# A change to a kernel

A Trainium2 kernel in raw Bass. Each change is traced through the code before it is run; then its result is given, and at the end why.

## The inputs

From the reference program:

~~~python
D_MODEL = 1024
BATCH = 1
SEQ = 256
DEPTH = 2
DEC_BATCH = 1
DEC_SEQ = 64
PAST_LEN = 128
CHUNK = 64
H_A = 4
DK_A = 128
DV_A = 128
CONV_W = 4
H_B = 4
DH_B = 64
BAND_CHUNKS = 8
REL_CLIP = 128
H_C = 4
DK_C = 64
DV_C = 64
ROPE_BASE = 10000.0
D_FF = 2816
EPS = 1e-6
NEG_INF = -1e30
MIX_A = H_A * DV_A
MIX_B = H_B * DH_B
MIX_C = H_C * DV_C
MIX = MIX_A + MIX_B + MIX_C
CONV_DIM = 2 * H_A * DK_A + H_A * DV_A
BAND = BAND_CHUNKS * CHUNK
IN_SIZES = (CONV_DIM, MIX_A, H_A, H_A, MIX_B, MIX_B, MIX_B, H_C * DK_C, H_C * DK_C, MIX_C, MIX_C)
IN_COLS = sum(IN_SIZES)
kernel_name = "hybrid_streaming_encoder_step"
_drawn_inputs = setup_inputs
def setup_inputs(seed: int = 0) -> dict:
    key = jax.random.key(seed)
    ks = jax.random.split(key, 32)
    f32 = jnp.float32
    nrm = lambda k, shape, scale: jax.random.normal(k, shape, f32) * scale
    band_len = min(BAND, PAST_LEN)
    dt = jnp.exp(jax.random.uniform(ks[20], (DEPTH, H_A), f32, math.log(1e-3), math.log(1e-1)))
    return {
        "x_prompt": nrm(ks[0], (BATCH, SEQ, D_MODEL), 1.0),
        "x_sample": nrm(ks[1], (DEC_BATCH, DEC_SEQ, D_MODEL), 1.0),
        "state_gdn": nrm(ks[2], (DEPTH, DEC_BATCH, H_A, DK_A, DV_A), DK_A ** -0.5),
        "state_conv": nrm(ks[3], (DEPTH, DEC_BATCH, CONV_W - 1, CONV_DIM), 1.0),
        "cache_band_k": nrm(ks[4], (DEPTH, DEC_BATCH, band_len, H_B, DH_B), 1.0),
        "cache_band_v": nrm(ks[5], (DEPTH, DEC_BATCH, band_len, H_B, DH_B), 1.0),
        "state_ret": nrm(ks[6], (DEPTH, DEC_BATCH, H_C, DK_C, DV_C), 0.5),
        "norm_ffn1": 1.0 + nrm(ks[7], (DEPTH, D_MODEL), 0.02),
        "w_ffn1_gate": nrm(ks[8], (DEPTH, D_MODEL, D_FF), D_MODEL ** -0.5),
        "w_ffn1_up": nrm(ks[9], (DEPTH, D_MODEL, D_FF), D_MODEL ** -0.5),
        "w_ffn1_down": nrm(ks[10], (DEPTH, D_FF, D_MODEL), D_FF ** -0.5),
        "norm_mix": 1.0 + nrm(ks[11], (DEPTH, D_MODEL), 0.02),
        "w_in": nrm(ks[12], (DEPTH, D_MODEL, IN_COLS), D_MODEL ** -0.5),
        "conv_w": nrm(ks[13], (DEPTH, CONV_W, CONV_DIM), CONV_W ** -0.5),
        "a_log": jnp.log(jax.random.uniform(ks[14], (DEPTH, H_A), f32, 1.0, 16.0)),
        "dt_bias": dt + jnp.log(-jnp.expm1(-dt)),
        "gdn_norm": 1.0 + nrm(ks[15], (DEPTH, DV_A), 0.02),
        "rel_bias": nrm(ks[16], (DEPTH, H_B, 2 * REL_CLIP + 1), 0.1),
        "w_out": nrm(ks[17], (DEPTH, MIX, D_MODEL), MIX ** -0.5),
        "norm_ffn2": 1.0 + nrm(ks[18], (DEPTH, D_MODEL), 0.02),
        "w_ffn2_gate": nrm(ks[19], (DEPTH, D_MODEL, D_FF), D_MODEL ** -0.5),
        "w_ffn2_up": nrm(ks[21], (DEPTH, D_MODEL, D_FF), D_MODEL ** -0.5),
        "w_ffn2_down": nrm(ks[22], (DEPTH, D_FF, D_MODEL), D_FF ** -0.5),
        "norm_final": 1.0 + nrm(ks[23], (D_MODEL,), 0.02),
    }
def setup_inputs(seed=0):
    import zlib
    import numpy as np
    out = dict(_drawn_inputs(seed))
    spreads = {}
    factors = {'norm_ffn1': 3.756,
     'gdn_norm': 22.617,
     'rel_bias': 23.104,
     'norm_ffn2': 5.332,
     'norm_final': 8.48,
     'cache_band_k': 3.996,
     'cache_band_v': 3.036}
    for name, (base, spread) in spreads.items():
        noise = np.random.default_rng([zlib.crc32(name.encode()), seed]).standard_normal(out[name].shape)
        drawn = base * np.exp(spread * noise) if base else spread * noise
        out[name] = jnp.asarray(drawn.astype(out[name].dtype))
    for name, factor in factors.items():
        out[name] = (out[name] * factor).astype(out[name].dtype)
    return out
~~~

## The kernel

This version passes the check below. Parts that the changes do not touch are left out, as marked.

~~~python
from contextlib import ExitStack
import math
import numpy as np
import concourse.bass as bass
from concourse import mybir
F32 = mybir.dt.float32
F32R = mybir.dt.float32r
ACT = mybir.ActivationFunctionType
ALU = mybir.AluOpType
AX_X = mybir.AxisListType.X
P = 128
DEPTH, D_MODEL, D_FF = 2, 1024, 2816
SEQ, DEC = 256, 64
T = SEQ + DEC
PAST = 128
EPS = 1e-6
NEG = -1e30
KD = D_MODEL // P
KF = D_FF // P
NJ = KF // 2
H = 4
CONV_W, CONV_DIM = 4, 1536
CB = CONV_DIM // P
IN_COLS = 3848
TAIL0 = 2048
REL = 257
PAD = CONV_W - 1
UPW = PAD + SEQ + PAD + DEC
CW = UPW - PAD
TILES = [(0, 0, 128), (128, 128, 128), (256, 256 + PAD, 64)]
LN_EXP = "natural_log_exp_and_others"
RAW, SPLIT = 4, 2
SLOT = 2048
DOWN_K = KF // 2
U_FFN = 2 * NJ + 2 * KD
U_FFN1, U_IN, U_OUT, U_FFN2 = 0, U_FFN, U_FFN + 16, U_FFN + 20
UNITS = 2 * U_FFN + 20
assert UNITS % RAW == 0
R_F1, R_MIX, R_F2, R_CONV, R_GDN, R_STATE, R_FINAL = 0, 8, 16, 24, 72, 73, 109
NPAR = 117
BUFFERS = ("vb", "kt", "aT", "Vt", "U", "Us", "Vn", "Ysb", "lm")
PAR_LOADS = 8
FIRST_CONSTS = 2 * P + 2
IN_UNITS = ([("conv", i, 256 * i) for i in range(4)] + [("tail", 0, TAIL0)]
            + [("conv", i, 256 * i) for i in (4, 5)]
            + [("kb", 0, 2312), ("qb", 0, 2056), ("vb", 0, 2568), ("z", 0, 1536), ("z", 1, 1792),
               ("qc", 0, 2824), ("kc", 0, 3080), ("vc", 0, 3336), ("gc", 0, 3592)])
CONV_UNIT = [0, 1, 2, 3, 5, 6]
LEVELS = {t: [s for s in (2, 4, 8, 16, 32, 64) if s < L] for t, (_, _, L) in enumerate(TILES)}
def weave(a, b):
    out, done = [], 0
    for i, x in enumerate(a):
        out.append(x)
        while done < len(b) and done * len(a) < (i + 1) * len(b):
            out.append(b[done])
            done += 1
    return out + b[done:]
def unit_steps(*ns):
    steps = []
    for n in ns:
        steps += [("part", n, i) for i in range(2 if IN_UNITS[n][0] == "tail" else 4)]
        if n < 15:
            steps += [("hi", n + 2), ("lo", n + 2)]
        steps += [("out", n)]
    return steps
def mix_steps():
    def levels(t):
        return [[("Y", t, s), ("Z", t, s)] for s in LEVELS[t]]
# ... lines 69 to 86 left out
    z_unit, heads = unit_steps(11), []
# ... lines 88 to 99 left out
STEPS = mix_steps()
SPLIT_ORDER = (4, 5, 0, 1, 2, 3, 6, 7)
NO_BANK = ("hi", "lo", "part", "out", "conv", "silu", "sq", "exps", "gates", "zs", "gs", "split",
           "project")
PER_TILE = ("vt", "D", "Bb", "G", "QK", "kt", "T1", "Y", "Z", "kS", "vn", "o", "Su", "on", "btok", "ctok", "cqk", "oC",
            "R")
def small_uses():
    yield ("stat", 0)
    for s in STEPS:
        if s[0] == "Z":
            yield ("Zt",) + s[1:]
            if s[2] != LEVELS[s[1]][-1]:
                yield s
        elif s[0] not in NO_BANK:
            yield s
    yield ("stat", 1)
    yield ("stat", 2)
NORMED = [s for s in STEPS if s[0] in ("on", "cv")]
LEVEL_DONE = {s[1:]: i + 1 for i, s in enumerate(s for s in STEPS if s[0] == "Z" and s[2] != LEVELS[s[1]][-1])}
assert STEPS.index(("bkc",)) < min(STEPS.index(("kS", 2)), STEPS.index(("oC", 2)))
assert STEPS.index(("oB", H - 1)) < STEPS.index(("out", 12))
SQ0, SQ_OUT = (0, 12), 8
ADD0, ADD_OUT = (0, KD), KD - 2
STORES = 10
USE = {key: (i % 4, i // 4) for i, key in enumerate(small_uses())}
def constants():
    i = np.arange(P)
    f = np.float32
    parts = {}
# ... lines 129 to 131 left out
    parts["qscale"] = np.full((P, 1), -0.5 * math.log(128.0), f)
    parts["utri"] = (i[:, None] <= i[None, :]).astype(f)
    parts["future"] = np.where(i[:, None] <= i[None, :], 0, NEG).astype(f)
    for s in (1, 2, 4, 8, 16, 32, 64):
        j, q = i[:, None], i[None, :]
        parts[f"level{s}"] = ((j // (2 * s) == q // (2 * s)) & (j // s % 2 == 0) & (q // s % 2 == 1)).astype(f)
    rot = np.zeros((P, P), f)
    for m in range(P):
        if m % 64 < 32:
# ... lines 141 to 145 left out
    half = 32
# ... lines 147 to 157 left out
    for L in (128, 64):
# ... lines 159 to 165 left out
def build(nc, x_prompt, x_sample, state_gdn, state_conv, cache_k, cache_v, state_ret, norm_ffn1, w_g1, w_u1, w_d1,
          norm_mix, w_in, conv_w, a_log, dt_bias, gdn_norm, rel_bias, w_out, norm_ffn2, w_g2, w_u2, w_d2,
          norm_final, consts, y_prompt, y_sample, p_gdn, p_conv, p_k, p_v, p_ret, s_gdn, s_conv, s_k, s_v, s_ret):
    _, CAT = constants()
    ctx = ExitStack()
    with ctx:
        def sb(name, shape, dt=F32):
            return ctx.enter_context(nc.sbuf_tensor(name, shape, dt))
        def sem(name):
            return ctx.enter_context(nc.semaphore(name))
        bias_copies = nc.dram_tensor("bias_copies", (P, H, 384), F32, kind="Internal")
# ... lines 177 to 195 left out
        with ExitStack() as ffn:
            act_hi = ffn.enter_context(nc.sbuf_tensor("act_hi", [P, KF, T], F32R))
            act_lo = ffn.enter_context(nc.sbuf_tensor("act_lo", [P, KF, T], F32R))
            gs = ffn.enter_context(nc.sbuf_tensor("gs", [P, 2, T], F32))
            prod = ffn.enter_context(nc.sbuf_tensor("prod", [P, 2, T], F32))
        with ExitStack() as ends:
            tok = ends.enter_context(nc.sbuf_tensor("tok", [P, 3, D_MODEL], F32))
            parrow = ends.enter_context(nc.sbuf_tensor("parrow", [NPAR, DEPTH, P], F32))
        with ExitStack() as shared:
            up = shared.enter_context(nc.sbuf_tensor("up", [P, 4, UPW], F32))
        with ExitStack() as shared:
            z = shared.enter_context(nc.sbuf_tensor("z", [P, 4, T], F32))
# ... lines 208 to 217 left out
        GX, AX, RX, G, BETA, ND, ED, NBE = range(8)
        rn = sb("rn", [P, 2, CW])
        edl = sb("edl", [P, 3, H])
        def square(buf, at=0, n=P):
            return buf.rearrange("p h l -> p (h l)")[:, at:at + H * n].rearrange("p (h l) -> p h l", h=H)
        B = []
        for t in range(2):
            names = "vb kt aT Vt U Us Vn" + (" Ysb lm" if t else "")
            B.append({n: sb(f"{n}{t}", [P, H, P])[:, :, :] for n in names.split()})
        B[0]["lm"], B[0]["Ysb"] = square(tmp[:, 0:4, :]), square(tmp[:, 0:4, :], H * P)
        half = H * DEC
        B.append(dict(U=square(B[1]["U"], 0, DEC), Us=square(B[1]["U"], half, DEC), Vn=square(B[1]["Us"], 0, DEC),
                      Ysb=square(B[1]["Us"], half, DEC), lm=square(B[1]["lm"], 0, DEC),
                      aT=square(B[1]["lm"], half, DEC), vb=B[1]["Vn"], kt=B[1]["Ysb"], Vt=square(rn[:, :, :], 0, DEC)))
        eD = square(tmp[:, 6:8, :])
        vn = B[0]["U"]
        osq, rno = (B[0][n].rearrange("p h l -> p (h l)") for n in ("Us", "Vn"))
# ... lines 235 to 247 left out
        psum = ctx.enter_context(nc.psum_tensor("psum", [P, 8, 512], F32))
        def C(name, rows=P, cols=None):
            at, n = CAT[name]
            return cst[0:rows, at:at + (cols or n)]
# ... lines 252 to 265 left out
        arrived = sem("arrived")
        names = ("gate_silu product act_hi_done act_lo_done x_updated sq_done squares_added rstd_done hf_done hh_done hl_done "
                 "unit_out conv_done last_kept pads_zero silu_done sq2_done rn_done qk_normed gates_in gates_act gates_done spread ed_done "
                 "eD_done lm_done tri_done level_done qs_done z_done gc_done gn_done gated maxima exps probs "
                 "rope_done upper_half qd_done oc_sq bias_masked opening act_step dve_step pool_step").split()
        S = {n: sem(n) for n in names}
        filled = [sem(f"filled{i}") for i in range(4)]
# ... lines 273 to 280 left out
        x_in = sem("x_in")
        def small(key):
            return psum[:, 4 + USE[key][0], :]
        def open_bank(pe, key):
            k, n = USE[key]
            if n:
                pe.wait_ge(drained[k], n)
        def fill(ins, key):
            ins.then_inc(filled[USE[key][0]], 1)
        def wait_filled(eng, key):
            k, n = USE[key]
            eng.wait_ge(filled[k], n + 1)
        def wait_drained(eng, key):
            k, n = USE[key]
            eng.wait_ge(drained[k], n + 1)
        class Engine:
            def __init__(self, eng, step):
                self.eng, self.step, self.counts = eng, step, {}
            def do(self, ins, name=None):
                name = name or self.step
                self.counts[name] = self.counts.get(name, 0) + 1
                ins.then_inc(S[name], 1)
                self.eng.wait_ge(S[name], self.counts[name])
            def drain(self, ins, key):
                k, n = USE[key]
                ins.then_inc(drained[k], 1)
                self.eng.wait_ge(drained[k], n + 1)
            def do_at(self, ins, s, value):
                ins.then_inc(s, 1)
                self.eng.wait_ge(s, value)
        def in_turn(eng, first, blocks, last, body):
            for n in range(first):
                body(n, 0)
            assert (blocks - first - last) % 2 == 0
            with eng.Fori(0, (blocks - first - last) // 2) as i:
                body(first, i)
                body(first + 1, i)
            for n in range(blocks - last, blocks):
                body(n, 0)
        def tap(b, j):
            return par[:, R_CONV + j * CB + b:R_CONV + j * CB + b + 1]
        block = ctx.enter_context(nc.Block())
        @block.sync
        def _(sp):
            def load(layer, u, i, src):
                sp.wait_ge(lo_done, layer * UNITS + 4 * i + u + 1)
                n = src.shape[1] * src.shape[2]
                dst = raw[:, u % RAW, 0:n].rearrange("p (k c) -> p k c", k=src.shape[1])
                sp.dma_start(dst, src).then_inc(landed[u % RAW], 16)
            def view(w, layer, row0, rows, col, cols):
                return w[bass.ds(layer, 1), row0:row0 + rows, bass.ds(col, cols)].rearrange(
                    "a (k p) c -> p (a k) c", p=P)
            def ffn_units(layer, u0, wg, wu, wd):
                def gate_up(j, i):
                    u = u0 + 2 * j
                    load(layer, u, i, view(wg, layer, 0, D_MODEL, (2 * i + j) * 256, 256))
                    load(layer, u + 1, i, view(wu, layer, 0, D_MODEL, (2 * i + j) * 256, 256))
                def down(b, i):
                    u = u0 + 2 * NJ + 2 * b
                    for r in range(2):
                        load(layer, u + r, i, view(wd, layer, r * DOWN_K * P, DOWN_K * P, (2 * i + b) * P, P))
                in_turn(sp, 1, NJ, 0, gate_up)
                in_turn(sp, 2, KD, 2, down)
# ... lines 344 to 354 left out
        def _(pool):
# ... lines 356 to 359 left out
            def idle(n):
                return pool.tensor_tensor(spare[:, n:n + 1], C("eps"), C("eps"), ALU.add)
            pool.wait_ge(first_load, 64)
            def low_parts(norm, me):
                for k in range(KD):
                    pool.wait_ge(S["hh_done"], norm * KD + k + 1)
                    me.do(pool.tensor_tensor(hl[:, k, :], tmp[:, k, 0:T], hh[:, k, :].bitcast(F32), ALU.subtract), "hl_done")
            def add_squares(f, me):
                def add(n, i):
                    if 0 < n < KD - 1:
                        pool.wait_ge(S["sq_done"], SQ0[f] + 2 * i + n + 1)
                        block = tmp[:, bass.ds(2 * i + n, 1), 0:T].rearrange("p a t -> p (a t)")
                        me.do_at(pool.tensor_tensor(tmp[:, 0, 0:T], tmp[:, 0, 0:T], block, ALU.add), S["squares_added"],
                                 ADD0[f] + 2 * i + n)
                in_turn(pool, 2, KD, 2, add)
            with pool.Fori(0, DEPTH) as layer:
# ... lines 376 to 382 left out
                for w, dst in ((a_log, ea), (dt_bias, dtb)):
                    pool.dma_start(dst[:, :], w[bass.ds(layer, 1)].to_broadcast([P, H])).then_inc(gate_loaded, 16)
                pool.dma_start(sS[:, :, :], state_gdn[bass.ds(layer, 1)].rearrange("a e h k v -> k (a e h) v")
                               ).then_inc(state_loaded, 16)
# ... lines 387 to 409 left out
                def store(dst, src):
                    nonlocal stores
                    pool.dma_start(dst, src).then_inc(stored, 16)
                    stores += 16
                one = bass.ds(layer, 1)
                for step in STEPS:
                    if step[0] == "D":
                        t = step[1]
                        L = TILES[t][2]
                        ug, bi = B[t]["Us"], B[t]["Vn"]
                        pool.wait_ge(S["gates_done"], 1)
                        if t == 2:
                            wait_drained(pool, ("Zt", 1, LEVELS[1][-1]))
                        for h in range(H):
                            me.do(pool.tensor_scalar(ug[0:L, h, 0:L], C("utri", L, L), gt[0:L, G, t, h:h + 1], None,
                                                     ALU.mult))
                            me.do(pool.tensor_scalar(bi[0:L, h, 0:L], C("ident", L, L), gt[0:L, BETA, t, h:h + 1],
                                                     None, ALU.mult), "spread" if h == H - 1 else None)
# ... lines 428 to 467 left out
            for t in range(3):
# ... lines 469 to 471 left out
                else:
                    pool.dma_start(y_sample[0], tok[0:DEC, 2, :]).then_inc(S["y_stored"], 16)
            pool.wait_ge(S["y_stored"], 48)
        @block.tensor
        def _(pe):
            def products(layer, u, i, nk, nb, hi, lo, banks, k0=0, start=True, stop=True, before=None):
                pe.wait_ge(lo_done, layer * UNITS + 4 * i + u + 1 + RAW)
                s, width = u % SPLIT, nb * P
# ... lines 480 to 490 left out
            def input_ready(norm):
                return lambda k: pe.wait_ge(S["hl_done"], norm * KD + k + 1)
            def ffn_products(layer, u0, f, norm):
                def gate_up(n, i):
                    u = u0 + 2 * n
                    if n:
                        pe.wait_ge(S["gate_silu"], NJ * f + 2 * i + n)
                    products(layer, u, i, KD, 2, hh, hl, (0, 1), before=None if n else input_ready(norm))
                    if n:
                        pe.wait_ge(S["product"], NJ * f + 2 * i + n)
                    products(layer, u + 1, i, KD, 2, hh, hl, (2, 3))
                def act_ready(k0):
                    return lambda k: pe.wait_ge(S["act_lo_done"], NJ * f + (k0 + k) // 2 + 1)
                def down(n, i):
                    u = u0 + 2 * NJ + 2 * n
                    if n == 0:
                        pe.wait_ge(S["gate_silu"], NJ * f + NJ)
                    if n >= 2:
                        pe.wait_ge(S["x_updated"], SQ0[f] + 2 * i + n - 1)
                    products(layer, u, i, DOWN_K, 1, act_hi, act_lo, (n % 2,), stop=False,
                             before=None if n else act_ready(0))
                    products(layer, u + 1, i, DOWN_K, 1, act_hi, act_lo, (n % 2,), k0=DOWN_K, start=False,
                             before=None if n else act_ready(DOWN_K))
# ... lines 514 to 520 left out
                fill(pe.matmul(small(stat)[:, 0:T], C("ones"), tmp[:, KD - 1, 0:T], start=False, stop=True), stat)
            def heads(key, L, width, lhs, rhs):
                bank = small(key)
                for h in range(H):
                    mm = pe.matmul(bank[0:L, h * width:(h + 1) * width], lhs(h), rhs(h), start=True, stop=True)
                fill(mm, key)
            def turn(out, src):
                n = src.shape[0]
                return pe.transpose(out, src, C("ident", n, n))
# ... lines 530 to 539 left out
            for n in range(DEPTH):
                turn(psum[:, 5 + n, 0:NPAR], parrow[:, n, :]).then_inc(par_turned, 1)
            with pe.Fori(0, DEPTH) as layer:
                pe.drain().then_inc(arrived, 1)
                pe.wait_ge(layer_open, layer + 1)
                ffn_products(layer, U_FFN1, 0, 0)
                for step in STEPS:
# ... lines 547 to 580 left out
                            mm.then_inc(unit_used, 1)
                    if kind in NO_BANK:
                        continue
                    if kind != "Z":
                        open_bank(pe, step)
                        bank = small(step)
                    if kind in PER_TILE:
                        c0, p0, L = TILES[t]
                        vb, kt, aT, Vt, U, Us, Vn, Ysb, lm = map(B[t].get, BUFFERS)
                        ug, bi = Us, Vn
                        q = lambda h: qkv[:, h, p0:p0 + L]
                        k = lambda h: qkv[:, H + h, p0:p0 + L]
                        state, rstate = (pS, pR) if t < 2 else (sS, sR)
# ... lines 594 to 630 left out
                    elif kind == "T1":
                        pe.wait_ge(S["tri_done"], t + 1)
                        for h in range(H):
                            mm = turn(bank[0:L, h * L:(h + 1) * L], Vt[0:L, h, 0:L])
                        fill(mm, step)
                    elif kind == "Y":
                        s = step[2]
                        if s == LEVELS[t][0]:
                            wait_drained(pe, ("T1", t))
                        else:
                            pe.wait_ge(S["level_done"], LEVEL_DONE[t, s // 2])
                            wait_drained(pe, ("Zt", t, s // 2))
                            wait_drained(pe, ("Z", t, s // 2))
                        heads(step, L, L, lambda h: Us[0:L, h, 0:L], lambda h: Vn[0:L, h, 0:L])
                    elif kind == "Z":
                        s = step[2]
                        wait_drained(pe, ("Y", t, s))
                        open_bank(pe, ("Zt", t, s))
                        heads(("Zt", t, s), L, L, lambda h: Ysb[0:L, h, 0:L], lambda h: Vt[0:L, h, 0:L])
                        if s != LEVELS[t][-1]:
                            open_bank(pe, step)
                            heads(step, L, L, lambda h: Vt[0:L, h, 0:L], lambda h: Ysb[0:L, h, 0:L])
                    elif kind == "kS":
                        heads(step, L, P, k, lambda h: state[:, h, :])
                    elif kind == "vn":
                        wait_drained(pe, ("Zt", t, LEVELS[t][-1]))
                        wait_drained(pe, ("kS", t) if t else ("vt", t))
                        heads(step, L, P, lambda h: Vt[0:L, h, 0:L], lambda h: vb[0:L, h, :])
                    elif kind == "o":
                        wait_drained(pe, ("vn", t))
                        if t:
                            pe.wait_ge(S["qs_done"], t)
                        for h in range(H):
                            if t:
# ... lines 665 to 668 left out
                    elif kind == "Su":
                        wait_drained(pe, ("kt", t))
                        heads(step, P, P, lambda h: kt[0:L, h, :], lambda h: vn[0:L, h, :])
                    elif kind == "on":
# ... lines 673 to 697 left out
                    elif kind == "pT":
                        pe.wait_ge(S["probs"], t + 1)
                        for n in range(3):
                            turn(bank[:, n * P:(n + 1) * P], prob[:, n * P:(n + 1) * P])
# ... lines 702 to 779 left out
        def _(act):
            A = act.activation
            def split_hi(layer, u, i=0, width=SLOT):
                act.wait_ge(landed[u % RAW], (layer * (UNITS // RAW) + i + u // RAW + 1) * 16)
                act.wait_ge(unit_used, layer * UNITS + 4 * i + u + 1)
                ins = A(whi[:, u % SPLIT, 0:width], raw[:, u % RAW, 0:width], ACT.Copy)
                ins.then_inc(hi_done, 1)
                act.wait_ge(hi_done, layer * UNITS + 4 * i + u + 1)
            def wait_products(layer, u, i=0):
                act.wait_ge(unit_used, layer * UNITS + 4 * i + u + 1 + SPLIT)
            def rsqrt(dst, src, scale, me, key, name, extra=0.0):
                me.drain(A(dst, src, ACT.Ln, bias=C("eps"), scale=scale), key)
                me.do(A(dst, dst, ACT.Exp, bias=extra, scale=-0.5), name)
            def ffn(layer, u0, f, norm, me):
                def gate_up(n, i):
                    u = u0 + 2 * n
                    at = bass.ds(2 * (2 * i + n), 2)
                    split_hi(layer, u + 1, i)
                    wait_products(layer, u, i)
                    if n:
                        act.wait_ge(S["product"], NJ * f + 2 * i + n)
                    me.do_at(A(gs[:, :, :], psum[:, 0:2, 0:T], ACT.Silu), S["gate_silu"], NJ * f + 2 * i + n + 1)
                    split_hi(layer, u + 2, i)
                    act.wait_ge(S["product"], NJ * f + 2 * i + n + 1)
                    me.do_at(A(act_hi[:, at, :], prod[:, :, :], ACT.Copy), S["act_hi_done"], NJ * f + 2 * i + n + 1)
                def down(n, i):
                    u = u0 + 2 * NJ + 2 * n
                    for r in range(2):
                        if u + r + 1 < UNITS:
                            split_hi(layer, u + r + 1, i, SLOT if n == KD - 1 and r else DOWN_K * P)
                    act.wait_ge(S["x_updated"], SQ0[f] + 2 * i + n + 1)
                    at = bass.ds(2 * i + n, 1)
                    me.do_at(A(tmp[:, at, 0:T], xT[:, at, :], ACT.Square), S["sq_done"], SQ0[f] + 2 * i + n + 1)
# ... lines 813 to 815 left out
            def apply_norm(norm, hf, me):
                for k in range(KD):
                    act.wait_ge(S["hf_done"], hf * KD + k + 1)
                    me.do(A(hh[:, k, :], tmp[:, k, 0:T], ACT.Copy), "hh_done")
            def statistics(i, me):
                key = ("stat", i)
                wait_filled(act, key)
                rsqrt(rstd[:, :], small(key)[:, 0:T], 1.0 / D_MODEL, me, key, "rstd_done")
# ... lines 824 to 848 left out
            with act.Fori(0, DEPTH) as layer:
# ... lines 850 to 858 left out
                for step in STEPS:
# ... lines 860 to 920 left out
                    elif kind == "D":
                        wait_filled(act, step)
                        if t:
                            if t == 2:
                                act.wait_ge(S["qs_done"], 1)
                            me.do(A(edl[:, t, :], wide(small(step))[:, :, L - 1], ACT.Exp))
                            me.do(A(eD[:, :, 0:L], wide(small(step)), ACT.Exp), "eD_done")
# ... lines 928 to 933 left out
                            me.drain(ins, step) if h == H - 1 else me.do(ins)
                    elif kind == "T1":
                        wait_filled(act, step)
                        me.drain(A(Vn[0:L, :, 0:L], wide(small(step))[0:L], ACT.Copy), step)
                    elif kind == "Y":
                        wait_filled(act, step)
                        me.drain(A(Ysb[0:L, :, 0:L], wide(small(step))[0:L], ACT.Copy), step)
                    elif kind == "vn":
                        wait_filled(act, step)
                        me.drain(A(vn[0:L, :, :].rearrange("p h v -> p (h v)"), small(step)[0:L, :], ACT.Copy), step)
# ... lines 944 to 947 left out
                    elif kind in ("on", "cv"):
                        wait_filled(act, step)
                        i = NORMED.index(step)
                        if i:
                            act.wait_ge(S["gated"], i)
                        n, scale = (H * L, 1.0 / P) if kind == "on" else (T, 1.0)
                        rsqrt(rno[:, 0:n], small(step)[:, 0:n], scale, me, step, "gn_done")
# ... lines 955 to 964 left out
                    elif kind == "sB":
                        act.wait_ge(S["maxima"], t + 1)
                        for n, (rows, a, b) in enumerate(((P, 0, P), (P, P, 3 * P), (DEC, 384, 576))):
                            me.do(A(prob[0:rows, a:b], prob[0:rows, a:b], ACT.Exp, bias=mx[0:rows, 0, n:n + 1],
# ... lines 969 to 987 left out
                    elif kind == "cm":
                        wait_drained(act, step)
                        act.wait_ge(S["qs_done"], 2)
                        me.do(A(tmp[:, 6 + t, 0:T], oC[:, t, :], ACT.Square), "oc_sq")
                    elif kind == "split":
# ... lines 993 to 995 left out
                        elif t == 2:
                            act.wait_ge(S["gated"], len(NORMED))
                        me.do(A(hh[:, k, :], tmp[:, k, 0:T], ACT.Copy), "hh_done")
                for d in range(4):
# ... lines 1000 to 1008 left out
            for t, (_, _, L) in enumerate(TILES):
                for half in range(2):
                    act.wait_ge(S["y_turned"], 2 * t + half + 1)
                    me.do(A(tok[0:L, t, half * 512:half * 512 + 512], psum[0:L, 2 * t + half, :], ACT.Copy), "y_out")
        @block.vector
        def _(dve):
            V = dve
            def split_lo(layer, u, i=0, width=SLOT):
                dve.wait_ge(hi_done, layer * UNITS + 4 * i + u + 1)
                s = u % SPLIT
                V.tensor_tensor(wlo[:, s, 0:width], raw[:, u % RAW, 0:width], whi[:, s, 0:width].bitcast(F32),
                                ALU.subtract).then_inc(lo_done, 1)
                dve.wait_ge(lo_done, layer * UNITS + 4 * i + u + 1 + RAW)
            def wait_products(layer, u, i=0):
                dve.wait_ge(unit_used, layer * UNITS + 4 * i + u + 1 + SPLIT)
            def apply_norm(col, me):
                for k in range(KD):
                    me.do(V.scalar_tensor_tensor(tmp[:, k, 0:T], xT[:, k, :], par[:, col + k:col + k + 1], rstd[:, :],
                                                 ALU.mult, ALU.mult), "hf_done")
# ... lines 1028 to 1042 left out
                def down(n, i):
                    u = u0 + 2 * NJ + 2 * n
                    for r in range(2):
                        if u + r + 1 < UNITS:
                            split_lo(layer, u + r + 1, i, SLOT if n == KD - 1 and r else DOWN_K * P)
                    wait_products(layer, u + 1, i)
                    x = xT[:, bass.ds(2 * i + n, 1), :].rearrange("p a t -> p (a t)")
                    me.do_at(V.scalar_tensor_tensor(x, psum[:, n % 2, 0:T], 0.5, x, ALU.mult, ALU.add), S["x_updated"],
                              SQ0[f] + 2 * i + n + 1)
# ... lines 1052 to 1057 left out
            with dve.Fori(0, DEPTH) as layer:
# ... lines 1059 to 1071 left out
                for step in STEPS:
                    kind, t = step[0], (step[1] if len(step) > 1 else None)
                    bank = small(step) if step in USE else None
                    if kind in PER_TILE:
                        c0, p0, L = TILES[t]
                        vb, kt, aT, Vt, U, Us, Vn, Ysb, lm = map(B[t].get, BUFFERS)
                        wide = lambda x: x[:, 0:H * L].rearrange("p (h l) -> p h l", h=H)
                        mask = lambda name: C(name, L, L)[:, None, :].to_broadcast([L, H, L])
                    if kind == "lo":
                        tail = t < len(IN_UNITS) and IN_UNITS[t][0] == "tail"
                        split_lo(layer, U_IN + t, 0, KD * P if tail else SLOT)
# ... lines 1083 to 1121 left out
                    elif kind == "D":
                        if t:
                            dve.wait_ge(S["eD_done"], t)
                        if t == 2:
                            wait_drained(dve, ("kt", 1))
                        wait_filled(dve, step)
                        for h in range(H):
# ... lines 1129 to 1131 left out
                    elif kind == "G":
                        dve.wait_ge(S["lm_done"], t + 1)
                        wait_filled(dve, step)
                        me.drain(V.tensor_tensor(U[0:L, :, 0:L], wide(bank)[0:L], lm[0:L, :, 0:L], ALU.mult), step)
# ... lines 1136 to 1138 left out
                    elif kind == "QK":
                        wait_filled(dve, step)
                        me.drain(V.tensor_tensor(aT[0:L, :, 0:L], wide(bank)[0:L], lm[0:L, :, 0:L], ALU.mult), step)
                        if t:
                            q = qkv[:, 0:H, p0:p0 + L]
                            me.do(V.tensor_tensor(q, q, eD[:, :, 0:L], ALU.mult), "qs_done")
                        me.do(V.tensor_tensor(Vt[0:L, :, 0:L], U[0:L, :, 0:L], mask("level1"), ALU.mult))
                        me.do(V.tensor_tensor(Vt[0:L, :, 0:L], mask("ident"), Vt[0:L, :, 0:L], ALU.subtract))
                        me.do(V.tensor_tensor(Us[0:L, :, 0:L], U[0:L, :, 0:L], mask("level2"), ALU.mult), "tri_done")
                    elif kind == "Z":
                        s = step[2]
                        if s != LEVELS[t][-1]:
                            wait_filled(dve, ("Y", t, s))
                            me.do(V.tensor_tensor(Us[0:L, :, 0:L], U[0:L, :, 0:L], mask(f"level{2 * s}"), ALU.mult),
                                  "level_done")
                        wait_filled(dve, ("Zt", t, s))
                        if s != LEVELS[t][-1]:
                            wait_filled(dve, step)
                        me.drain(V.tensor_tensor(Vt[0:L, :, 0:L], Vt[0:L, :, 0:L], wide(small(("Zt", t, s)))[0:L],
                                                 ALU.subtract), ("Zt", t, s))
                        if s != LEVELS[t][-1]:
                            me.drain(V.tensor_tensor(Vn[0:L, :, 0:L], Vn[0:L, :, 0:L], wide(bank)[0:L], ALU.subtract), step)
                    elif kind == "kS":
                        wait_filled(dve, step)
                        for h in range(H):
# ... lines 1164 to 1176 left out
                    elif kind == "on":
                        dve.wait_ge(S["gn_done"], NORMED.index(step) + 1)
                        dve.wait_ge(S["z_done"], 1)
                        dst = tmp[:, 0:H, c0:c0 + L]
                        me.do(V.tensor_tensor(dst, qkv[:, 0:H, p0:p0 + L], wide(rno), ALU.mult))
# ... lines 1182 to 1192 left out
                    elif kind == "sB":
# ... lines 1194 to 1199 left out
                        me.do(V.tensor_scalar(mx[:, 0, :], mx[:, 0, :], -1.0, None, ALU.mult), "maxima")
                        dve.wait_ge(S["exps"], t + 1)
                        me.do(V.reciprocal(mx[:, 2, :], mx[:, 1, :]))
                        for n, (rows, a, b) in enumerate(parts):
# ... lines 1204 to 1247 left out
                        me.do(V.tensor_tensor(dst, dst, gc[:, t, :], ALU.mult), "gated")
# ... lines 1249 to 1262 left out
_INS = ["x_prompt", "x_sample", "state_gdn", "state_conv", "cache_band_k", "cache_band_v", "state_ret", "norm_ffn1",
        "w_ffn1_gate", "w_ffn1_up", "w_ffn1_down", "norm_mix", "w_in", "conv_w", "a_log", "dt_bias", "gdn_norm",
        "rel_bias", "w_out", "norm_ffn2", "w_ffn2_gate", "w_ffn2_up", "w_ffn2_down", "norm_final"]
_OUTS = [(1, SEQ, D_MODEL), (1, DEC, D_MODEL),
# ... lines 1267 to 1270 left out
def kernel(**inputs):
# ... lines 1272 to 1278 left out
    for name, a in arrays.items():
        args.append(nc.dram_tensor(name, a.shape, mybir.dt.from_np(a.dtype), kind="ExternalInput").ap())
    for i, shape in enumerate(_OUTS):
        args.append(nc.dram_tensor(f"out_{i}", shape, F32, kind="ExternalOutput").ap())
# ... lines 1283 to 1286 left out
~~~

## The check

Each version is built for the chip and then run in the instruction-level simulator with its race detector on. The run must end, and the outputs must be finite and agree with the reference within bounds. A version can fail by a data race, a semaphore race, a deadlock, NaN or inf, wrong values, a read of memory that it has not written, or a refusal by the build. The simulator fills memory that was never written with NaN and refuses most reads of bytes that still belong to an earlier tile.

## Change 1, to the kernel above

~~~diff
--- before.py
+++ after.py
@@ -46,6 +46,7 @@
             + [("kb", 0, 2312), ("qb", 0, 2056), ("vb", 0, 2568), ("z", 0, 1536), ("z", 1, 1792),
                ("qc", 0, 2824), ("kc", 0, 3080), ("vc", 0, 3336), ("gc", 0, 3592)])
 CONV_UNIT = [0, 1, 2, 3, 5, 6]
+HB = 64
 LEVELS = {t: [s for s in (2, 4, 8, 16, 32, 64) if s < L] for t, (_, _, L) in enumerate(TILES)}
 def weave(a, b):
     out, done = [], 0
@@ -106,16 +107,11 @@
 def small_uses():
     yield ("stat", 0)
     for s in STEPS:
-        if s[0] == "Z":
-            yield ("Zt",) + s[1:]
-            if s[2] != LEVELS[s[1]][-1]:
-                yield s
-        elif s[0] not in NO_BANK:
+        if s[0] not in NO_BANK:
             yield s
     yield ("stat", 1)
     yield ("stat", 2)
 NORMED = [s for s in STEPS if s[0] in ("on", "cv")]
-LEVEL_DONE = {s[1:]: i + 1 for i, s in enumerate(s for s in STEPS if s[0] == "Z" and s[2] != LEVELS[s[1]][-1])}
 assert STEPS.index(("bkc",)) < min(STEPS.index(("kS", 2)), STEPS.index(("oC", 2)))
 assert STEPS.index(("oB", H - 1)) < STEPS.index(("out", 12))
 SQ0, SQ_OUT = (0, 12), 8
@@ -132,9 +128,11 @@
     parts["qscale"] = np.full((P, 1), -0.5 * math.log(128.0), f)
     parts["utri"] = (i[:, None] <= i[None, :]).astype(f)
     parts["future"] = np.where(i[:, None] <= i[None, :], 0, NEG).astype(f)
-    for s in (1, 2, 4, 8, 16, 32, 64):
-        j, q = i[:, None], i[None, :]
-        parts[f"level{s}"] = ((j // (2 * s) == q // (2 * s)) & (j // s % 2 == 0) & (q // s % 2 == 1)).astype(f)
+    j, q = i[:, None] % HB, i[None, 0:HB]
+    parts["block_ident"] = (j == q).astype(f)
+    parts["level1"] = ((j // 2 == q // 2) & (j % 2 == 0) & (q % 2 == 1)).astype(f)
+    for s in (2, 4, 8, 16, 32):
+        parts[f"below{s}"] = ((j // (2 * s) == q // (2 * s)) & (j // s % 2 == 1) & (q // s % 2 == 0)).astype(f)
     rot = np.zeros((P, P), f)
     for m in range(P):
         if m % 64 < 32:
@@ -226,9 +224,14 @@
             B.append({n: sb(f"{n}{t}", [P, H, P])[:, :, :] for n in names.split()})
         B[0]["lm"], B[0]["Ysb"] = square(tmp[:, 0:4, :]), square(tmp[:, 0:4, :], H * P)
         half = H * DEC
-        B.append(dict(U=square(B[1]["U"], 0, DEC), Us=square(B[1]["U"], half, DEC), Vn=square(B[1]["Us"], 0, DEC),
-                      Ysb=square(B[1]["Us"], half, DEC), lm=square(B[1]["lm"], 0, DEC),
-                      aT=square(B[1]["lm"], half, DEC), vb=B[1]["Vn"], kt=B[1]["Ysb"], Vt=square(rn[:, :, :], 0, DEC)))
+        B.append(dict(U=square(B[1]["U"], 0, DEC), Us=square(B[1]["U"], half, DEC), Vn=B[1]["Us"],
+                      Ysb=square(rn[:, :, :], 0, DEC), lm=square(B[1]["lm"], 0, DEC),
+                      aT=square(B[1]["lm"], half, DEC), vb=B[1]["Vn"], kt=B[1]["Ysb"], Vt=None))
+        def both(Vn, L):
+            v = Vn.rearrange("p h l -> p (h l)").rearrange("p (a h l) -> p a h l", a=2, h=H)
+            return v[0:L, 0], v[0:L, 1]
+        def halves(L):
+            return [slice(HB * c, HB * c + HB) for c in range(L // HB)]
         eD = square(tmp[:, 6:8, :])
         vn = B[0]["U"]
         osq, rno = (B[0][n].rearrange("p h l -> p (h l)") for n in ("Us", "Vn"))
@@ -266,7 +269,7 @@
         arrived = sem("arrived")
         names = ("gate_silu product act_hi_done act_lo_done x_updated sq_done squares_added rstd_done hf_done hh_done hl_done "
                  "unit_out conv_done last_kept pads_zero silu_done sq2_done rn_done qk_normed gates_in gates_act gates_done spread ed_done "
-                 "eD_done lm_done tri_done level_done qs_done z_done gc_done gn_done gated maxima exps probs "
+                 "eD_done lm_done tri_done assembled qs_done z_done gc_done gn_done gated maxima exps probs "
                  "rope_done upper_half qd_done oc_sq bias_masked opening act_step dve_step pool_step").split()
         S = {n: sem(n) for n in names}
         filled = [sem(f"filled{i}") for i in range(4)]
@@ -419,7 +422,12 @@
                         ug, bi = B[t]["Us"], B[t]["Vn"]
                         pool.wait_ge(S["gates_done"], 1)
                         if t == 2:
-                            wait_drained(pool, ("Zt", 1, LEVELS[1][-1]))
+                            wait_drained(pool, ("Z", 1, LEVELS[1][-1]))
+                            pool.wait_ge(S["assembled"], 2)
+                        if t == 2:
+                            bi = square(bi, 0, DEC)
+                        else:
+                            me.do(pool.memset(B[t]["Vt"][HB:P, :, 0:HB], 0.0))
                         for h in range(H):
                             me.do(pool.tensor_scalar(ug[0:L, h, 0:L], C("utri", L, L), gt[0:L, G, t, h:h + 1], None,
                                                      ALU.mult))
@@ -587,7 +595,8 @@
                     if kind in PER_TILE:
                         c0, p0, L = TILES[t]
                         vb, kt, aT, Vt, U, Us, Vn, Ysb, lm = map(B[t].get, BUFFERS)
-                        ug, bi = Us, Vn
+                        ug, bi = Us, square(Vn, 0, L)
+                        Wt, Wn = both(Vn, L)
                         q = lambda h: qkv[:, h, p0:p0 + L]
                         k = lambda h: qkv[:, H + h, p0:p0 + L]
                         state, rstate = (pS, pR) if t < 2 else (sS, sR)
@@ -631,31 +640,49 @@
                     elif kind == "T1":
                         pe.wait_ge(S["tri_done"], t + 1)
                         for h in range(H):
-                            mm = turn(bank[0:L, h * L:(h + 1) * L], Vt[0:L, h, 0:L])
+                            for r in halves(L):
+                                mm = pe.matmul(bank[r, h * HB:(h + 1) * HB], Wt[r, h, :], C("block_ident")[r, :],
+                                               start=True, stop=True)
                         fill(mm, step)
                     elif kind == "Y":
                         s = step[2]
                         if s == LEVELS[t][0]:
                             wait_drained(pe, ("T1", t))
                         else:
-                            pe.wait_ge(S["level_done"], LEVEL_DONE[t, s // 2])
-                            wait_drained(pe, ("Zt", t, s // 2))
                             wait_drained(pe, ("Z", t, s // 2))
-                        heads(step, L, L, lambda h: Us[0:L, h, 0:L], lambda h: Vn[0:L, h, 0:L])
+                        for h in range(H):
+                            cols = slice(h * HB, (h + 1) * HB)
+                            if s == HB:
+                                mm = pe.matmul(bank[HB:P, cols], U[0:HB, h, HB:P], Wn[0:HB, h, :], start=True, stop=True)
+                                continue
+                            for r in halves(L):
+                                mm = pe.matmul(bank[r, cols], U[r, h, r], Wn[r, h, :], start=True, stop=True)
+                        fill(mm, step)
                     elif kind == "Z":
                         s = step[2]
                         wait_drained(pe, ("Y", t, s))
-                        open_bank(pe, ("Zt", t, s))
-                        heads(("Zt", t, s), L, L, lambda h: Ysb[0:L, h, 0:L], lambda h: Vt[0:L, h, 0:L])
+                        for h in range(H):
+                            cols = slice(h * HB, (h + 1) * HB)
+                            if s == HB:
+                                mm = pe.matmul(bank[0:HB, cols], Ysb[HB:P, h, 0:HB], Wt[HB:P, h, :], start=True, stop=True)
+                                continue
+                            for r in halves(L):
+                                mm = pe.matmul(bank[r, cols], Ysb[r, h, 0:HB], Wt[r, h, :], start=True, stop=True)
                         if s != LEVELS[t][-1]:
-                            open_bank(pe, step)
-                            heads(step, L, L, lambda h: Vt[0:L, h, 0:L], lambda h: Ysb[0:L, h, 0:L])
+                            for h in range(H):
+                                cols = slice((H + h) * HB, (H + h + 1) * HB)
+                                for r in halves(L):
+                                    mm = pe.matmul(bank[r, cols], Wt[r, h, :], Ysb[r, h, 0:HB], start=True, stop=True)
+                        fill(mm, step)
                     elif kind == "kS":
                         heads(step, L, P, k, lambda h: state[:, h, :])
                     elif kind == "vn":
-                        wait_drained(pe, ("Zt", t, LEVELS[t][-1]))
+                        wait_drained(pe, ("Z", t, LEVELS[t][-1]))
+                        if t < 2:
+                            pe.wait_ge(S["assembled"], t + 1)
                         wait_drained(pe, ("kS", t) if t else ("vt", t))
-                        heads(step, L, P, lambda h: Vt[0:L, h, 0:L], lambda h: vb[0:L, h, :])
+                        solved = Wt if t == 2 else Vt
+                        heads(step, L, P, lambda h: solved[0:L, h, 0:L], lambda h: vb[0:L, h, :])
                     elif kind == "o":
                         wait_drained(pe, ("vn", t))
                         if t:
@@ -934,10 +961,15 @@
                             me.drain(ins, step) if h == H - 1 else me.do(ins)
                     elif kind == "T1":
                         wait_filled(act, step)
-                        me.drain(A(Vn[0:L, :, 0:L], wide(small(step))[0:L], ACT.Copy), step)
-                    elif kind == "Y":
+                        me.drain(A(both(Vn, L)[1], small(step)[0:L, 0:H * HB].rearrange("p (h l) -> p h l", h=H),
+                                   ACT.Copy), step)
+                    elif kind == "Y" and step[2] == HB:
                         wait_filled(act, step)
-                        me.drain(A(Ysb[0:L, :, 0:L], wide(small(step))[0:L], ACT.Copy), step)
+                        me.drain(A(Ysb[HB:P, :, 0:HB], small(step)[HB:P, 0:H * HB].rearrange("p (h l) -> p h l", h=H),
+                                   ACT.Copy), step)
+                        Wt, _ = both(Vn, L)
+                        for n, r in enumerate(halves(L)):
+                            me.do(A(Vt[r, :, r], Wt[r, :, :], ACT.Copy), "assembled" if n else None)
                     elif kind == "vn":
                         wait_filled(act, step)
                         me.drain(A(vn[0:L, :, :].rearrange("p h v -> p (h v)"), small(step)[0:L, :], ACT.Copy), step)
@@ -1076,7 +1108,7 @@
                         c0, p0, L = TILES[t]
                         vb, kt, aT, Vt, U, Us, Vn, Ysb, lm = map(B[t].get, BUFFERS)
                         wide = lambda x: x[:, 0:H * L].rearrange("p (h l) -> p h l", h=H)
-                        mask = lambda name: C(name, L, L)[:, None, :].to_broadcast([L, H, L])
+                        blocks = lambda name, r: C(name)[r, None, :].to_broadcast([r.stop - r.start, H, HB])
                     if kind == "lo":
                         tail = t < len(IN_UNITS) and IN_UNITS[t][0] == "tail"
                         split_lo(layer, U_IN + t, 0, KD * P if tail else SLOT)
@@ -1142,22 +1174,25 @@
                         if t:
                             q = qkv[:, 0:H, p0:p0 + L]
                             me.do(V.tensor_tensor(q, q, eD[:, :, 0:L], ALU.mult), "qs_done")
-                        me.do(V.tensor_tensor(Vt[0:L, :, 0:L], U[0:L, :, 0:L], mask("level1"), ALU.mult))
-                        me.do(V.tensor_tensor(Vt[0:L, :, 0:L], mask("ident"), Vt[0:L, :, 0:L], ALU.subtract))
-                        me.do(V.tensor_tensor(Us[0:L, :, 0:L], U[0:L, :, 0:L], mask("level2"), ALU.mult), "tri_done")
+                        Wt, _ = both(Vn, L)
+                        for r in halves(L):
+                            me.do(V.scalar_tensor_tensor(Wt[r, :, :], U[r, :, r], -1.0, blocks("level1", r), ALU.mult, ALU.mult))
+                        me.do(V.tensor_tensor(Wt, Wt, blocks("block_ident", slice(0, L)), ALU.add), "tri_done")
+                    elif kind == "Y" and step[2] != HB:
+                        wait_filled(dve, step)
+                        me.drain(V.tensor_tensor(Ysb[0:L, :, 0:HB], bank[0:L, 0:H * HB].rearrange("p (h l) -> p h l", h=H),
+                                                 blocks(f"below{step[2]}", slice(0, L)), ALU.mult), step)
                     elif kind == "Z":
                         s = step[2]
-                        if s != LEVELS[t][-1]:
-                            wait_filled(dve, ("Y", t, s))
-                            me.do(V.tensor_tensor(Us[0:L, :, 0:L], U[0:L, :, 0:L], mask(f"level{2 * s}"), ALU.mult),
-                                  "level_done")
-                        wait_filled(dve, ("Zt", t, s))
-                        if s != LEVELS[t][-1]:
-                            wait_filled(dve, step)
-                        me.drain(V.tensor_tensor(Vt[0:L, :, 0:L], Vt[0:L, :, 0:L], wide(small(("Zt", t, s)))[0:L],
-                                                 ALU.subtract), ("Zt", t, s))
-                        if s != LEVELS[t][-1]:
-                            me.drain(V.tensor_tensor(Vn[0:L, :, 0:L], Vn[0:L, :, 0:L], wide(bank)[0:L], ALU.subtract), step)
+                        wait_filled(dve, step)
+                        both_flat = Vn.rearrange("p h l -> p (h l)")
+                        if s == HB:
+                            me.drain(V.tensor_scalar(Vt[0:HB, :, HB:P], bank[0:HB, 0:H * HB].rearrange(
+                                "p (h l) -> p h l", h=H), -1.0, None, ALU.mult), step)
+                        else:
+                            n = H * HB * (1 if s == LEVELS[t][-1] else 2)
+                            me.drain(V.tensor_tensor(both_flat[0:L, 0:n], both_flat[0:L, 0:n], bank[0:L, 0:n],
+                                                     ALU.subtract), step)
                     elif kind == "kS":
                         wait_filled(dve, step)
                         for h in range(H):
~~~

### Trace

1. Hunks in order.
 - `HB = 64` is added.
 - `small_uses` drops the `Zt` uses; every `Z` becomes one ordinary use. `LEVEL_DONE` goes.
 - Constants: `block_ident`, a 64-wide `level1` and `below{s}` replace `level{s}`.
 - Tile 2 buffers: `Vn` is all of `B[1]["Us"]`, `Ysb` moves to `rn`, `Vt` is None. `both` and `halves` are added.
 - Semaphore `level_done` becomes `assembled`.
 - Pool `D`: new waits for tile 2, a memset of `Vt[64:128, :, 0:64]` for tiles 0 and 1.
 - PE: `bi`, `Wt`, `Wn`; `T1`, `Y`, `Z` rewritten with 64-row matmuls; `vn` gets new waits and reads `solved`.
 - ACT: `T1`, `Y` at 64 and the two assembling copies.
 - DVE: `QK` builds `Wt`, `Y` below 64 is masked, `Z` is rewritten.

2. Shapes of the solve. `both(Vn, L)` views 512 columns as two groups of 4 × 64, so `Wt` is columns 0:256 and `Wn` 256:512. `halves(128)` is rows 0:64 and 64:128, `halves(64)` only rows 0:64. For `T1`, `Wt[r, h, :]` and `block_ident[r, :]` share their start partition, and the output rows are the same `r`; row tile and column tile are both 0 or 64. The Trainium skill's TensorE page allows tile starts at 0/32/64/96, so the operands are placed legally.

3. Does `start=True` on eight matmuls in one bank destroy anything? The Trainium skill's PSUM page says that `first_mm` clears bits and not data, and nothing here accumulates afterwards. Two row tiles writing one bank would be a concern only for the same bank × quadrant; rows 0:64 and 64:128 are different quadrants. At `s == HB`, `Y` reads rows 0:64 and writes rows 64:128, in one tile only. No loss here.

4. `Wt` overwrites `bi` inside `Vn` on DVE at `QK`. Could PE still be reading `bi`? DVE's `wait_filled(dve, step)` for `QK` waits for a PE increment; matmuls complete in program order, and the list in `PER_TILE` places `Bb` ahead of `QK`. The actual order is in `mix_steps`, partly left out. No fault shows in the printed lines.

5. Assembly of `Vt`. Pool zeroes the lower left block, with `me.do` waiting on it before `spread`. ACT copies the two diagonal blocks, with `assembled` incremented on the second after the first was waited for. DVE writes `Vt[0:HB, :, HB:P]` in `Z` at 64. PE's `vn` waits `("Z", t, 64)` drained and `assembled >= t + 1`. All four blocks are written before the read. Tile 2 uses `Wt` and never touches `Vt`, which is None.

6. Tile 2 aliases. Pool waits for the drain of `("Z", 1, 64)` and `assembled >= 2` before writing `ug` in `B[1]["U"]`, whose last reader is `Y(1, 64)`. That `Y` precedes the `Z`, so the write is behind it. `vb` for tile 2 lies over `Vn` of tile 1, which ACT reads while assembling; the writer of `vb` at `vt` is in left-out lines, so this point stays undecided.

7. Which bank does the new `Z` write on PE? The preamble of the PE step loop is unchanged, since the hunk starts below it at `if kind in PER_TILE:`:
 `if kind != "Z":`
 `    open_bank(pe, step)`
 `    bank = small(step)`
 For a `Z`, neither line runs. The old branch called `open_bank` itself and let `heads(key, ...)` set its own `bank = small(key)`. The new branch deletes both and writes `bank[r, cols]`. Does anything between set `bank` for `Z`? The printed `PER_TILE` block sets only buffers, and the new `Z` branch begins with `wait_drained(pe, ("Y", t, s))`. So `bank` is the bank of the latest earlier PE step that was not `Z` and not in `NO_BANK`.

8. Run with numbers. Let `Y(0, 2)` have use index 4m, thus bank 4 + 0 = 4. If `Z(0, 2)` follows directly, its use index is 4m + 1, bank 5. PE writes its 16 products to bank 4, then `fill(mm, step)` increments `filled[1]`. DVE has `bank = small(step)`, which is bank 5, waits `filled[1] >= m + 1`, and subtracts whatever an earlier use left in bank 5 from `Wt` and `Wn`. The correction that was computed is never read. This mismatch holds for every `Z` directly behind its `Y`, as two consecutive uses cannot share a bank.

9. If another bank-using step X that is not a `Z` lies between `Y` and `Z`, `bank` is X's. PE then writes into X's bank after waiting only for `Y`'s drain. X's reader on ACT or DVE has been released by `filled` and may be reading those columns. Nothing orders PE's `Z` write against that read: the waits in `Z` name only `("Y", t, s)`. That is a write against a read in one PSUM bank. `mix_steps` and its `weave` calls are partly left out, so the spacing is not printed; `levels` returning separate pairs for weaving makes X likely at some levels.

10. The missing `open_bank` has a second effect. The prior occupant of `Z`'s own bank, four uses back, need not be drained. PE increments `filled[k]` for `Z` regardless, and DVE can read bank k while ACT still reads the earlier product there. The Trainium skill's PSUM page counts two engines in one bank × quadrant, reads against reads included, as a collision. The increments of `drained[k]` from ACT and DVE are then unordered too, so a semaphore race is possible beside it.

11. Does it hang instead? The counts still add up: each `Z` has one fill and one drain, and later `open_bank` calls expect n drains. No cycle appears.

12. DVE and ACT operands checked briefly: DVE's `tensor_tensor` in `Z` takes one PSUM input and one SBUF input starting at partition 0; ACT's `Ysb[HB:P]` copy starts at 64 on both sides. Legal.

13. Weighing. Certain from printed lines: PE's `Z` writes a stale bank without opening its own, and wherever `Z` directly follows `Y`, DVE reads another bank, giving wrong values at the end. Unordered PSUM access follows wherever another banked step that is not a `Z` stands between, or an earlier occupant is undrained; the detector would meet it during the run, before any comparison of outputs. Forecast: a data race in PSUM in the level steps, with wrong values the alternative should the hidden order happen to separate all accesses.

Verdict before the run: it fails with a data race (chance of passing: 3 in 100).

### Result

The version failed with a data race.

~~~text
PsumBankConflict: PSUM bank conflict (core 0): DVE READ(psum) and the earlier PE WRITE(psum) both use PSUM bank 4, partitions 0-31, and nothing orders them: the earlier instruction is PE instruction #2257 and engine DVE is only synchronized with PE instructions through #2236.
Prior Instruction I-2526 :  PE Matmult out=[dt.float32@psum_set+2304:[[4096, 64], [1, 64]]] in=[dt.float32@tmp_set+512:[[2584, 64], [1, 64]], dt.float32@Vn0_set:[[512, 64], [1, 64]]] start_tensor_calc=True stop_tensor_calc=True tile_size=(64, 64) tile_position=(0, 0) 
Current Instruction I-6403 : DVE TensorTensor wait:S[filled0]>=9 out=[dt.float32@Ysb1_set:[[512, 128], [128, 4], [1, 64]]] in=[dt.float32@psum_set+2048:[[4096, 128], [1, 256]], dt.float32@cst_set+642:[[2638, 128], [0, 4], [1, 64]]] op=AluOpType.mult  update:S[drained0]++1
~~~

## Trying a fix

Step 9 found it: `Z` for tile 0 (`tmp_set+512` is `Ysb`, with `Vn0_set`) wrote psum+2304, column 256 of bank 4, while DVE reads tile 1's `Y` there (`Ysb1_set`, `filled0>=9`). PE must open and select `Z`'s own bank; its branch already waits for `Y`.

~~~diff
--- before.py
+++ after.py
@@ -662,4 +662,6 @@
                         s = step[2]
                         wait_drained(pe, ("Y", t, s))
+                        open_bank(pe, step)
+                        bank = small(step)
                         for h in range(H):
                             cols = slice(h * HB, (h + 1) * HB)
~~~

`Z` now writes the bank that its `fill` announces and DVE reads, after the earlier occupant is drained. The counts stay at one fill and one drain per use, and all engines follow `STEPS`, so no cyclic wait is expected. The remaining risk is a fault hidden so far: ACT's assembling read of tile 1's `Vn` against the left-out writer of tile 2's `vb`. The printed arithmetic of the solve appears consistent, so a pass is likely. Chance of passing: 84 in 100.

The patched version passed the check.

The run confirms the cause: with `open_bank(pe, step)` and `bank = small(step)` in the `Z` branch the check passes, though the patched version was not run on a chip. The patch cures the fault and keeps all of the change. It gives up only the unprotected early write, since `Z` now waits for its own bank's earlier occupant. The feared conflict over tile 2's `vb`, a guess at left-out lines, did not show.

## Why change 1 failed

The deciding rule comes from the kernel's own protocol: a small bank may be written only after its earlier occupant's drain, and `fill` must announce the bank that was written. In the original kernel the `Z` branch's own `open_bank` calls and the `bank = small(key)` inside `heads` kept it, so the preamble could skip `Z`. The two accesses in the message touch different columns, but the checker's rule is per bank and partitions. The same `Z` also writes its first products, before the reported one, to columns 0:256 of that stale bank. DVE reads exactly those columns, so the products of `Y` could be overwritten as well. A chip would be harmed too: the Trainium skill's PSUM page reports `PSUM_COLLISION` for a TensorE write beside a VectorE read of one bank and quadrant.

The trace in hindsight. Steps 7 and 9 decided it. The result settles step 9's doubt: X is a `Y` of tile 1 below 64, since DVE multiplies by a mask into `Ysb1`. The spacing itself rested on left-out lines, as did step 4's order and step 6's open point about `vb`; the patched version's run reported no fault at either.

Step 3's "would be a concern only for the same bank × quadrant" is narrower than one sentence of the PSUM page, which also quotes AWS that different row tiles cannot access the same bank at the same time; its measurement covers the same quadrant. The patched version keeps those matmuls, and its pass settles nothing there for a chip.

The message shows neither step 8's direct succession nor step 10's undrained occupant. The patched version rules out the wrong bank of step 8 and the undrained occupant of step 10, since `Z` now selects and opens its own bank.

To carry over. When a branch stops selecting and opening its own PSUM bank and relies on a shared preamble, check that the preamble's conditions still let that step kind through, and which earlier step's bank the variable holds if not.
